# A change to a kernel

A Trainium2 kernel in raw Bass. Each change is traced through the code before it is run; then its result is given, and at the end why.

## The inputs

From the reference program:

~~~python
D_MODEL = 1024
BATCH = 1
SEQ = 1024
DEPTH = 1
MEM_LEN = 256
D_MIX = D_MODEL
GLA_WIDTH = D_MIX // 2
GLA_HEADS = 4
GLA_DV = GLA_WIDTH // GLA_HEADS
GLA_DK = GLA_DV // 2
GLA_KEY_WIDTH = GLA_HEADS * GLA_DK
GATE_RANK = 16
GATE_TAU = 16.0
CHUNK = 64
CONV_WIDTH = D_MIX - GLA_WIDTH
CONV_KERNEL = 31
IN_SIZES = (GLA_KEY_WIDTH, GLA_KEY_WIDTH, GLA_WIDTH, GLA_WIDTH, GATE_RANK, GATE_RANK, 2 * CONV_WIDTH)
IN_WIDTH = sum(IN_SIZES)
XATTN_HEADS = 4
XATTN_DH = D_MODEL // XATTN_HEADS
N_EXPERTS = 32
TOP_K = 4
D_FF_EXPERT = D_MODEL
SWIGLU_ALPHA = 1.702
SWIGLU_LIMIT = 7.0
MOE_BLOCK = 128
RMS_EPS = 1e-6
LN_EPS = 1e-5
kernel_name = "hybrid_gla_conformer_moe_encoder"
_drawn_inputs = setup_inputs
def setup_inputs(seed: int = 0) -> dict:
    key = jax.random.key(seed)
    ks = jax.random.split(key, 32)
    f32 = jnp.float32
    nrm = lambda k, shape, s: jax.random.normal(k, shape, f32) * s
    L = DEPTH
    return {
        "x": nrm(ks[0], (BATCH, SEQ, D_MODEL), 1.0),
        "mem": nrm(ks[1], (BATCH, MEM_LEN, D_MODEL), 1.0),
        "norm_mix_g": 1.0 + nrm(ks[2], (L, D_MODEL), 0.02),
        "w_in": nrm(ks[3], (L, D_MODEL, IN_WIDTH), D_MODEL ** -0.5),
        "gate_w2_fwd": nrm(ks[4], (L, GATE_RANK, GLA_KEY_WIDTH), GATE_RANK ** -0.5),
        "gate_b_fwd": nrm(ks[5], (L, GLA_KEY_WIDTH), 0.1),
        "gate_w2_bwd": nrm(ks[6], (L, GATE_RANK, GLA_KEY_WIDTH), GATE_RANK ** -0.5),
        "gate_b_bwd": nrm(ks[7], (L, GLA_KEY_WIDTH), 0.1),
        "gla_norm_g": 1.0 + nrm(ks[8], (L, GLA_DV), 0.02),
        "conv_w": nrm(ks[9], (L, CONV_KERNEL, CONV_WIDTH), CONV_KERNEL ** -0.5),
        "conv_b": nrm(ks[10], (L, CONV_WIDTH), 0.02),
        "conv_ln_g": 1.0 + nrm(ks[11], (L, CONV_WIDTH), 0.02),
        "conv_ln_b": nrm(ks[12], (L, CONV_WIDTH), 0.02),
        "w_out": nrm(ks[13], (L, D_MIX, D_MODEL), D_MIX ** -0.5),
        "norm_xattn_g": 1.0 + nrm(ks[14], (L, D_MODEL), 0.02),
        "norm_mem_g": 1.0 + nrm(ks[15], (L, D_MODEL), 0.02),
        "xattn_wq": nrm(ks[16], (L, D_MODEL, D_MODEL), D_MODEL ** -0.5),
        "xattn_wk": nrm(ks[17], (L, D_MODEL, D_MODEL), D_MODEL ** -0.5),
        "xattn_wv": nrm(ks[18], (L, D_MODEL, D_MODEL), D_MODEL ** -0.5),
        "xattn_wo": nrm(ks[19], (L, D_MODEL, D_MODEL), D_MODEL ** -0.5),
        "norm_ffn_g": 1.0 + nrm(ks[20], (L, D_MODEL), 0.02),
        "router_w": nrm(ks[21], (L, D_MODEL, N_EXPERTS), D_MODEL ** -0.5),
        "router_b": nrm(ks[22], (L, N_EXPERTS), 0.01),
        "exp_w_up": nrm(ks[23], (L, N_EXPERTS, D_MODEL, 2 * D_FF_EXPERT), D_MODEL ** -0.5),
        "exp_b_up": nrm(ks[24], (L, N_EXPERTS, 2 * D_FF_EXPERT), 0.02),
        "exp_w_down": nrm(ks[25], (L, N_EXPERTS, D_FF_EXPERT, D_MODEL), D_FF_EXPERT ** -0.5),
        "exp_b_down": nrm(ks[26], (L, N_EXPERTS, D_MODEL), 0.02),
        "final_norm_g": 1.0 + nrm(ks[27], (D_MODEL,), 0.02),
    }
def setup_inputs(seed=0):
    import zlib
    import numpy as np
    out = dict(_drawn_inputs(seed))
    spreads = {}
    factors = {'norm_xattn_g': 4.807,
     'norm_mem_g': 3.534,
     'exp_b_up': 5.799,
     'exp_b_down': 17.812,
     'final_norm_g': 9.719,
     'norm_ffn_g': 3.727,
     'router_b': 6.42}
    for name, (base, spread) in spreads.items():
        noise = np.random.default_rng([zlib.crc32(name.encode()), seed]).standard_normal(out[name].shape)
        drawn = base * np.exp(spread * noise) if base else spread * noise
        out[name] = __import__('jax').numpy.asarray(drawn.astype(out[name].dtype))
    for name, factor in factors.items():
        out[name] = (out[name] * factor).astype(out[name].dtype)
    return out
~~~

## The kernel

This version passes the check below. Parts that the changes do not touch are left out, as marked.

~~~python
from contextlib import ExitStack
import concourse.bass as bass
from concourse import mybir
F = mybir.dt.float32
FR = mybir.dt.float32r
BF = mybir.dt.bfloat16
I32 = mybir.dt.int32
U32 = mybir.dt.uint32
U8 = mybir.dt.uint8
ALU = mybir.AluOpType
ACT = mybir.ActivationFunctionType
X = mybir.AxisListType.X
P = 128
S = 1024
D = 1024
KT = D // P
TT = S // P
# ... lines 18 to 28 left out
XDH = D // XH
E = 32
TOPK = 4
FF = 1024
ALPHA, LIMIT = 1.702, 7.0
RMS_EPS, LN_EPS = 1e-6, 1e-5
Q0, K0, V0, R0 = 0, GK, 2 * GK, 2 * GK + GW
# ... lines 36 to 45 stand in the diff
BASE = 16512
def build(nc, A):
    with ExitStack() as ctx:
        def sb(name, shape, dt, kib):
            return nc.alloc_sbuf_tensor_at(name, shape, dt, offset=BASE + int(kib * KIB))
        def sem(name):
            return ctx.enter_context(nc.semaphore(name))
        arena = ctx.enter_context(nc.sbuf_tensor("arena", [P, 212800], U8))
        assert arena is not None
        PS = ctx.enter_context(nc.psum_tensor("PS", [P, 8, 512], F))
# ... lines 56 to 63 left out
        EX = sb("EX", [P, 2, S], F, 48)
# ... lines 65 to 68 left out
        xres = sb("xres", [P, TT, D], F, 64)
# ... lines 70 to 105 left out
        ones = sb("ones", [P, P], F, 197.5)
        before = sb("before", [P, P], F, 198)
        masks = sb("masks", [P, 7, P], U8, 198.5)
        W2 = sb("W2", [2 * RANK, 2, GK], F, 199.5)
        PV = sb("PV", [P, 64], F, 201.5)
        CWT = sb("CWT", [P, TAPS * CT], F, 201.75)
        ngb = sb("ngb", [P, GDV], F, 202.25)
        st8 = sb("st8", [P, 4, 32], F, 202.75)
# ... lines 114 to 119 left out
        pid = sb("pid", [P, 8], F, 205.5)
        iot = sb("iot", [P, P], F, 206)
# ... lines 122 to 127 left out
        IX = sb("IX", [P, TT, 8], U32, 107.25)
        IXf = sb("IXf", [P, TT, 8], F, 107.5)
        gsum = sb("gsum", [P, 2, TT], F, 107.75)
        OH = sb("OH", [P, TT, TOPK, E], F, 108)
        M = sb("M", [P, TT, E], F, 112)
# ... lines 133 to 142 stand in the diff
        di = sb("di", [P, 3, TT * TOPK], I32, 141)
        df = sb("df", [P, 3, TT * TOPK], F, 141.5)
        Mb = sb("Mb", [P, TT, E], BF, 142)
        onesb = sb("onesb", [P, P], BF, 142.5)
        beforeb = sb("beforeb", [P, P], BF, 142.75)
# ... lines 148 to 157 stand in the diff
        pmi = sb("pmi", [P, 2], I32, 200.6875)
        SEL = sb("SEL", [P, P], BF, 200.75)
        vt = sb("vt", [P, 4, NV], F, 201)
        NRAW, NSPL = 4, 4
        raw = sb("raw", [P, NRAW, 4, 512], F, 0)
# ... lines 163 to 168 left out
        xs = sb("xs", [P, 2, D], F, 160)
        glu = sb("glu", [P, 2, 512], F, 168)
        sgm = sb("sgm", [P, 2, 512], F, 172)
# ... lines 172 to 183 stand in the diff
        s_w2z = sem("w2_zeroed")
        s_pvt = sem("vectors_transposed")
# ... lines 186 to 218 left out
        s_rpar, s_ffg, s_h3s = sem("router_loaded"), sem("final_gain_loaded"), sem("h3_stored")
        s_h3e, s_lgp, s_lg, s_top, s_rt = (
            sem(n) for n in ("h3_turned_out", "logit_product", "logits", "top8", "routing_step"))
        s_gx, s_rk, s_rg, s_oh, s_tm, s_gdt, s_gde, s_bd, s_bdr = (
            sem(n) for n in ("gate_exp", "rank_product", "r_gated", "row_onehot", "token_map_product",
                             "gates_turned", "gates_turned_out", "bias_down_product", "bias_down_added"))
        s_bup, s_tab, s_rmi = sem("bias_parts"), sem("tables_ready"), sem("partition_ids")
        s_raw = [sem(f"expert_chunk_loaded{i}") for i in range(NRAW)]
        s_whi, s_wlv, s_wlp, s_wmm = (sem(n) for n in ("chunk_hi", "chunk_lo_by_vector", "chunk_lo_by_pool",
                                                       "chunk_multiplied"))
        s_idx, s_xsl, s_xt, s_xhi, s_xlo = (sem(n) for n in ("index_column", "tokens_gathered", "tokens_turned",
                                                             "tokens_hi", "tokens_lo"))
        s_bsel, s_g, s_upr, s_sg, s_hid, s_ht, s_hhi, s_hlo = (
# ... lines 232 to 240 stand in the diff
        mem_in = A["mem"][0].rearrange("(t p) d -> p t d", p=P)
        out_v = A["out"][0].rearrange("(t p) d -> p t d", p=P)
# ... lines 243 to 262 left out
        GM, ZB, CB, LG_, LB = 0, 8, 12, 16, 20
# ... lines 264 to 270 left out
        def wait_lo(eng, t, c):
            if c % 3 == 0:
                eng.wait_ge(s_wlp, 4 * t + (c - 3) // 3)
            else:
                eng.wait_ge(s_wlv, 8 * t + (c - 3) - (c - 3) // 3)
        def wait_raw(eng, t, c):
            eng.wait_ge(s_raw[chunk_slot(c, NRAW)], 16 * 12 // NRAW * t + 16 * ((c - 4) // NRAW + 1))
# ... lines 278 to 281 left out
        def _(sp):
            sp.dma_start(mem_tm[:], mem_in).then_inc(norms["m"]["loaded"], 16)
            for i in range(4):
                sp.dma_start(xres[:, 2 * i:2 * i + 2, :], x_in[:, 2 * i:2 * i + 2, :]).then_inc(s_xld[i], 16)
            for g, (w, c0) in enumerate(chunks):
                if 2 <= g < N_IN + NR:
                    last = used[min(g, N_IN + 1) - 2]
                    sp.wait_ge(s_mm[last[0]], last[1])
                elif g >= NR:
                    sp.wait_ge(s_mm[used[g - NR][0]], used[g - NR][1])
                sp.dma_start(ring[:, slot_of[g]], w[:, c0:c0 + 256].rearrange("(k p) n -> p k n", p=P)
# ... lines 293 to 299 stand in the diff
                    sp.dma_start(xres[:], x_in).then_inc(s_xre, 16)
            for t in range(TT):
                sp.wait_ge(norms["z"]["scaled"], t + 1)
                sp.dma_start(h3_dram[P * t:P * (t + 1), :], h3[:, t, :]).then_inc(s_h3s, 16)
            def load_chunk(t, c, e_up, e_dn, fresh=False):
                if not fresh:
                    wait_lo(sp, t, c - NRAW)
                if e_dn is None or c < 8:
                    j = c - 4 if e_dn is None and c >= 4 else c
                    w, e, col = w_up, e_up, UPCOL[j // 2]
                else:
                    j = c - 8
                    w, e, col = w_dn, e_dn, 512 * (j // 2)
                src = w[bass.ds(e, 1), 512 * (j % 2):512 * (j % 2 + 1), col:col + 512]
                sp.dma_start(raw[:, chunk_slot(c, NRAW)], src.rearrange("e (k p) n -> p (e k) n", p=P)
                             ).then_inc(s_raw[chunk_slot(c, NRAW)], 16)
            def expert(t):
                return sp.value_load(VT[0:1, 0, bass.ds(t, 1)], min_val=0, max_val=E - 1)
# ... lines 318 to 325 stand in the diff
                with sp.If(t <= used_):
                    eu, ed, en = expert(t), expert(t - 1), expert(t + 1)
                    for c in range(3, 12):
                        load_chunk(t, c, eu, ed)
                    for c in range(3):
                        load_chunk(t + 1, c, en, ed)
            wait_lo(sp, used_ + 1, 1)
# ... lines 333 to 338 stand in the diff
            for i in range(2):
                sp.wait_ge(s_out[i], 16 * TT // 2)
        @block.gpsimd
        def _(pool):
            nc.gpsimd.memset(ones[:], 1.0).then_inc(s_const, 1)
            nc.gpsimd.memset(W2[:], 0.0).then_inc(s_w2z, 1)
            pool.wait_ge(s_const, 1)
            nc.gpsimd.affine_select(out=ident[:], in_=ones[:], compare_op=ALU.is_equal, fill=0.0, base=0,
                                    pattern=[[-1, P]], channel_multiplier=1).then_inc(s_const, 1)
            nc.gpsimd.affine_select(out=before[:], in_=ones[:], compare_op=ALU.is_gt, fill=0.0, base=0,
# ... lines 349 to 355 stand in the diff
            for c in range(CT):
                nc.gpsimd.memset(u_pad[:, c, 0:PAD], 0.0).then_inc(s_pad, 1)
                nc.gpsimd.memset(u_pad[:, c, PAD + S:UW], 0.0).then_inc(s_pad, 1)
            def w_in_lo(c):
                pool.wait_ge(s_dhi, c + 1)
                nc.gpsimd.tensor_tensor(wiL[:, slot_of[c]], ring[:, slot_of[c]], wiH[c % 2][:].bitcast(F),
                                        ALU.subtract).then_inc(s_dlp, 1)
# ... lines 363 to 384 left out
            for i in (1, 0):
                pool.wait_ge(s_yh, 2 - i)
                two = slice(2 * i, 2 * i + 2)
                nc.gpsimd.tensor_tensor(yL[:, two, :], yT[:, two, :], yH[i][:].bitcast(F), ALU.subtract
# ... lines 389 to 392 left out
                w_out_lo(c)
# ... lines 394 to 399 stand in the diff
            def part(ins):
# ... lines 401 to 406 left out
            for rows in (b1, b2):
                part(nc.gpsimd.tensor_tensor(bstage[rows, :], bstage[rows, :], bup[rows, :], ALU.subtract))
            for rows in (b1, b2):
                part(nc.gpsimd.tensor_copy(bup[rows, :], bstage[rows, :]))
            part(nc.gpsimd.tensor_tensor(bstage[b2, :], bstage[b2, :], bup[b2, :], ALU.subtract))
            part(nc.gpsimd.tensor_copy(bup[b2, :], bstage[b2, :]))
# ... lines 413 to 426 stand in the diff
                                        whi[:, chunk_slot(c, NSPL), :].bitcast(F), ALU.subtract
                                        ).then_inc(s_wlp, 1)
# ... lines 429 to 435 stand in the diff
            pool.wait_ge(s_xt, 1)
# ... lines 437 to 439 left out
            pool.wait_ge(s_xt, 2)
# ... lines 441 to 446 stand in the diff
                        lo_by_pool(t, c)
                    pool.wait_ge(s_xt, t + 2)
# ... lines 449 to 464 stand in the diff
            act.dma_start(gmb[:], A["norm_mix_g"][0].partition_broadcast(P)).then_inc(s_gmb, 16)
# ... lines 466 to 473 left out
            def norm_stats(n, src, tiles):
                N = norms[n]
                for t in range(tiles):
# ... lines 477 to 486 left out
                    nc.scalar.activation(sig[:], src[:, t, :], ACT.Square,
                                         accum_out=st8[:, 0, t:t + 1]).then_inc(N["stats_by_scalar"], 1)
                act.wait_ge(N["stats_by_vector"], 1)
                nc.scalar.activation(st8[:, 2, 0:tiles], st8[:, 1, 0:tiles], ACT.Sqrt).then_inc(N["stats_by_scalar"], 1)
# ... lines 491 to 497 left out
            def drain_memory(groups):
                for n in groups:
                    d = drain("mem", n)
                    dst = kx[:, n, :] if n < 8 else vx[:, n % 2, 256 * ((n - 8) // 2):256 * ((n - 8) // 2 + 1)]
                    nc.scalar.copy(dst, PS[:, 4 + n % 4, 0:256]).then_inc(d, 1)
# ... lines 503 to 507 left out
            def split_w_in(c):
# ... lines 509 to 511 left out
                nc.scalar.copy(wiH[c % 2][:], ring[:, slot_of[c]]).then_inc(s_dhi, 1)
# ... lines 513 to 519 left out
            for th in range(2):
# ... lines 521 to 523 left out
                nc.scalar.copy(gT[:, 512 * th:512 * (th + 1)], PS[0:2 * RANK, n % 8, :]).then_inc(d, 1)
# ... lines 525 to 569 left out
            for c in range(CT):
                act.wait_ge(s_lnv, 12 + c)
                act.wait_ge(s_lnp, 4)
                nc.scalar.activation(o_gla[:, 2 * c:2 * c + 2, :], yT[:, c, :].rearrange("p (a b) -> p a b", a=2),
                                     ACT.Identity, bias=PV[:, LB + c:LB + c + 1],
                                     scale=PV[:, LG_ + c:LG_ + c + 1]).then_inc(s_lna, 1)
            for c in range(CT):
                act.wait_ge(s_lna, 6 + c)
                nc.scalar.activation(yT[:, c, :], yT[:, c, :], ACT.Sigmoid, bias=PV[:, LB + c:LB + c + 1],
                                     scale=PV[:, LG_ + c:LG_ + c + 1]).then_inc(s_lna, 1)
# ... lines 580 to 589 left out
            for p in range(2):
# ... lines 591 to 620 left out
                for n in range(16):
# ... lines 622 to 624 left out
                    nc.scalar.activation(sig[:, P * (n % 8):P * (n % 8 + 1)], PS[:, n % 4, 0:P], ACT.Square,
                                         accum_out=st8[:, 0, GH * w + h:GH * w + h + 1]).then_inc(s_osq, 1)
                    nc.scalar.copy(o_gla[:, w, GDV * h:GDV * (h + 1)], PS[:, n % 4, 0:P]).then_inc(s_oe, 1)
            act.wait_ge(s_ov, 1)
            nc.scalar.activation(st8[:, 2, :], st8[:, 1, :], ACT.Sqrt).then_inc(s_oa, 1)
            split_y(0)
            for b in range(2):
                for c in range(CT):
                    n = 2 * c + b
                    act.wait_ge(s_at, CT * b + c + 1)
                    nc.scalar.copy(aH[:, c, 512 * b:512 * (b + 1)], PS[:, n, :]).then_inc(s_ae, 1)
# ... lines 636 to 640 left out
            def split_wq(c):
# ... lines 642 to 646 left out
                nc.scalar.copy(wqH[c % 2][:], ring[:, slot_of[g_q + c]]).then_inc(s_dhi, 1)
# ... lines 648 to 656 left out
            for n in range(16):
                d = drain("q", n)
                nc.scalar.copy(qxT[:, n // 2, 512 * (n % 2):512 * (n % 2 + 1)], bank_groups(n)).then_inc(d, 1)
# ... lines 660 to 667 left out
            def split_wo(c):
# ... lines 669 to 671 left out
                nc.scalar.copy(woH[c % 2][:], ring[:, slot_of[g_o + c]]).then_inc(s_dhi, 1)
            split_wo(0)
            for h in range(XH):
                for t in range(TT):
# ... lines 676 to 679 left out
                    nc.scalar.activation(pr[:, n % 4, :], score_bank(n), ACT.Exp, bias=smx[:, n % 4, 1:2],
                                         scale=XDH ** -0.5, accum_out=smx[:, n % 4, 2:3]).then_inc(s_pe, 1)
# ... lines 682 to 709 left out
            nc.scalar.activation(Gt[:], Gt[:], ACT.Exp).then_inc(s_gx, 1)
            for b in range(2):
                act.wait_ge(s_gdt, b + 1)
                nc.scalar.copy(GDT[:, 512 * b:512 * (b + 1)], PS[0:E, b, :]).then_inc(s_gde, 1)
            def split_hi(t, c, first=False):
                wait_raw(act, t, c)
                if not first:
# ... lines 717 to 723 stand in the diff
                    for i in range(2):
                        ins = nc.scalar.copy(hi[:, b, 4 * i:4 * i + 4, :].rearrange("p k c -> p (k c)"),
# ... lines 726 to 738 left out
            def expert_sigmoid(t, i, both):
                def one(blocks):
                    act.wait_ge(s_g, 2 * t + i + 1)
                    nc.scalar.activation(sgm[:, 0:blocks, :], glu[:, 0:blocks, :], ACT.Sigmoid, scale=ALPHA
# ... lines 743 to 746 left out
                    one(1)
# ... lines 748 to 765 stand in the diff
            nc.scalar.copy(smx[:, 0, 1:2], st8[:, 0, 0:1]).then_inc(s_yev, 1)
            tokens_hi(0)
            both0 = two_blocks(0)
            for c in range(4, 9):
                split_hi(0, c, first=c < 4 + NSPL)
# ... lines 771 to 779 left out
            with act.Fori(1, NVIS + 1) as t:
                with act.If(t <= used_):
# ... lines 782 to 796 left out
                    split_hi(t + 1, 1)
# ... lines 798 to 811 stand in the diff
            nc.vector.tensor_tensor(xor[:], xor[:], mtmp[:].bitcast(I32), ALU.bitwise_xor).then_inc(s_mask, 1)
            for l, s in enumerate(LEVELS):
                dve.wait_ge(s_mask, 2 * l + 1)
                nc.vector.tensor_scalar(mtmp[:], xor[:], float(2 * s), None, ALU.is_lt).then_inc(s_mask, 1)
# ... lines 816 to 822 left out
            def norm_scale(n, src, tiles, g, dst):
                N = norms[n]
                dve.wait_ge(N["stats_by_scalar"], tiles)
                nc.vector.tensor_scalar(st8[:, 1, 0:tiles], st8[:, 0, 0:tiles], 1.0 / D, RMS_EPS,
                                        ALU.mult, ALU.add).then_inc(N["stats_by_vector"], 1)
                dve.wait_ge(N["stats_by_scalar"], tiles + 1)
                nc.vector.reciprocal(st8[:, 3, 0:tiles], st8[:, 2, 0:tiles]).then_inc(N["stats_by_vector"], 1)
# ... lines 830 to 847 left out
            def split_norm(n, gain, gain_loaded, low_part):
# ... lines 849 to 853 left out
                nc.vector.reciprocal(st8[:, 3, 0:TT], st8[:, 2, 0:TT]).then_inc(N["stats_by_vector"], 1)
# ... lines 855 to 919 left out
            for p in range(2):
# ... lines 921 to 933 left out
                for d, dst in ((0, Bf), (1, Rb)):
                    for w in range(TT):
                        nc.vector.tensor_tensor_scan(out=dst[:, P * w:P * (w + 1)], data0=ones[:],
                                                     data1=EX[:, d, P * w:P * (w + 1)], initial=0.0,
# ... lines 938 to 1067 left out
            def wo_lo(c):
                dve.wait_ge(s_dhi, N_IN + 8 + c + 1)
                nc.vector.tensor_tensor(woL[c % 2][:], ring[:, slot_of[len(chunks) - 4 + c]], woH[c % 2][:].bitcast(F),
                                        ALU.subtract).then_inc(s_dlv, 1)
            def xout_lo(h):
                for b in range(4):
                    dve.wait_ge(s_ax, 4 * h + b + 1)
                    k, cols = 2 * h + b // 2, slice(512 * (b % 2), 512 * (b % 2 + 1))
                    nc.vector.tensor_tensor(oxL[:, k, cols], PS[:, 4 + b, :], oxH[:, k, cols].bitcast(F),
                                            ALU.subtract).then_inc(s_axl, 1)
            wo_lo(0)
            def normalise(n):
                m = smx[:, n % 4, :]
                dve.wait_ge(s_pe, n + 1)
                nc.vector.reciprocal(m[:, 3:4], m[:, 2:3]).then_inc(s_sv, 1)
# ... lines 1083 to 1085 left out
            for h in range(XH):
                for t in range(TT):
# ... lines 1088 to 1092 left out
                    nc.vector.reduce_max(m[:, 0:1], score_bank(n), X).then_inc(s_sv, 1)
# ... lines 1094 to 1109 left out
            nc.vector.reciprocal(st8[:, 3, 0:TT], st8[:, 2, 0:TT]).then_inc(N["stats_by_vector"], 1)
            dve.wait_ge(N["stats_by_vector"], 2)
            dve.wait_ge(s_rpar, 3 * 16)
            def logits(t):
                dve.wait_ge(s_lgp, t + 1)
                nc.vector.tensor_tensor(LG[:, t, :], PS[:, 4 + t % 2, 0:E], rbb[:], ALU.add).then_inc(s_lg, 1)
# ... lines 1116 to 1130 left out
            def step(ins):
                nonlocal rt
                rt += 1
                ins.then_inc(s_rt, 1)
                dve.wait_ge(s_rt, rt)
# ... lines 1136 to 1150 left out
            tA = tmpA[:, 0:TT * TOPK * E].rearrange("p (t k e) -> p t k e", t=TT, k=TOPK)
            for k in range(TOPK):
                step(nc.vector.tensor_tensor(tA[:, :, k, :], OH[:, :, k, :],
                                             Gt[:, :, k:k + 1].broadcast_to([P, TT, E]), ALU.mult))
# ... lines 1155 to 1196 stand in the diff
            tB = tmpA[:, 0:NV * E].rearrange("p (v e) -> p v e", e=E)
# ... lines 1198 to 1224 stand in the diff
            for t in range(TT):
                for b in range(2):
                    n = 2 * t + b
                    dve.wait_ge(s_bd, n + 1)
                    xh = xres[:, t, 512 * b:512 * (b + 1)]
                    nc.vector.tensor_tensor(xh, xh, PS[:, n % 4, :], ALU.add).then_inc(s_bdr, 1)
            dve.wait_ge(s_bdr, 2 * TT)
            def lo_by_vector(t, c):
                dve.wait_ge(s_whi, 12 * t + c - 3)
                nc.vector.tensor_tensor(wlo[:, chunk_slot(c, NSPL), :], raw[:, chunk_slot(c, NRAW), :],
# ... lines 1235 to 1241 stand in the diff
                for b in range(blocks):
                    for i in range(2):
                        ins = nc.vector.tensor_tensor(flat(lo, b, i), PS[:, 4 + 2 * b + i, :],
                                                      flat(hi, b, i).bitcast(F), ALU.subtract)
# ... lines 1246 to 1291 left out
            used_ = dve.value_load(usedb[0:1, 0:1], min_val=1, max_val=NVIS)
# ... lines 1293 to 1310 left out
            with dve.Fori(1, NVIS + 1) as t:
                with dve.If(t <= used_):
# ... lines 1313 to 1325 left out
                    tokens_lo(t + 1)
                    lo_by_vector(t + 1, 1)
# ... lines 1328 to 1357 stand in the diff
            pe.wait_ge(s_const, 2)
            pe.wait_ge(s_par, 10 * 16)
# ... lines 1360 to 1605 left out
            for t in range(TT):
# ... lines 1607 to 1614 left out
                if t:
# ... lines 1616 to 1622 stand in the diff
                for j in range(t):
# ... lines 1624 to 1634 left out
            def down_bias(i):
                if i >= 4:
                    pe.wait_ge(s_bdr, i - 3)
# ... lines 1638 to 1642 left out
            for i in range(4):
# ... lines 1644 to 1652 stand in the diff
                down_bias(i)
# ... lines 1654 to 1660 stand in the diff
                        ins = pe.transpose(PS[:, 4 + 2 * b + k // 4, P * (k % 4):P * (k % 4 + 1)],
                                           src[:, b, P * k:P * (k + 1)], ident[:])
# ... lines 1663 to 1686 left out
            def up(t, both, c0):
                def all_groups(blocks):
                    for i in range(4):
                        if i < 2:
                            if c0 == 0:
                                pe.wait_ge(s_yev, 2 * t - 1 + i)
# ... lines 1693 to 1722 left out
            used_ = pe.value_load(usedb[0:1, 0:1], min_val=1, max_val=NVIS)
# ... lines 1724 to 1756 left out
~~~

## The check

Each version is built for the chip and then run in the instruction-level simulator with its race detector on. The run must end, and the outputs must be finite and agree with the reference within bounds. A version can fail by a data race, a semaphore race, a deadlock, NaN or inf, wrong values, a read of memory that it has not written, or a refusal by the build. The simulator fills memory that was never written with NaN and refuses most reads of bytes that still belong to an earlier tile.

## Change 1, to the kernel above

~~~diff
--- before.py
+++ after.py
@@ -36,10 +36,9 @@
 G0 = R0 + GW
 A0 = G0 + 2 * RANK
 B0 = A0 + CW_
-NBLK = (S * TOPK + E * (P - 1) + P - 1) // P
-NB = 66
 NVIS = (S * TOPK + E * (2 * P - 1)) // (2 * P)
 NV = NVIS + 3
+NB = 2 * NV
 RT_M, RT_GD = 9, 17
 LEVELS = [64, 32, 16, 8, 4, 2, 1]
 KIB = 1024
@@ -133,10 +132,10 @@
         slot0 = sb("slot0", [P, TT, E], F, 113)
         ex1 = sb("ex1", [P, 8, E], F, 114)
         exi = sb("exi", [P, 2, E], I32, 115)
-        tmpA = sb("tmpA", [P, NB * E], F, 116)
+        tmpA = sb("tmpA", [P, NV * E], F, 116)
         tmpC = sb("tmpC", [P, NV * E], F, 168)
         rowhot = sb("rowhot", [P, 2, TOPK, P], F, 125)
-        blkhot = sb("blkhot", [P, TT * TOPK, NB], F, 175)
+        blkhot = sb("blkhot", [P, 2, TOPK, 2, NB], F, 175)
         GD = sb("GD", [P, TT, E], F, 132)
         GDT = sb("GDT", [E, S], F, 133)
         bdn = sb("bdn", [E, D], F, 137)
@@ -148,10 +147,13 @@
         gfb = sb("gfb", [P, D], F, 189)
         bstage = sb("bstage", [P, 2 * FF], F, 152)
         Gt = sb("Gt", [P, TT, TOPK], F, 198.5)
-        rowof = sb("rowof", [P, TT * TOPK], U32, 198.75)
-        TM = sb("TM", [P, NB], U32, 199)
+        row_gate = sb("row_gate", [P, NB], F, 204.5)
+        TS = sb("TS", [P, NB], U32, 205)
+        TG = sb("TG", [P, NB], U32, 203.5)
+        pad_rows = sb("pad_rows", [P, NB], F, 204)
+        idxs = sb("idxs", [P, 2], U32, 198.75)
         EB = sb("EB", [P, NV], F, 199.375)
-        VT = sb("VT", [P, 3, NV], I32, 199.625)
+        VT = sb("VT", [P, 2, NV], I32, 199.625)
         usedb = sb("usedb", [P, 1], I32, 200.5)
         idxc = sb("idxc", [P, 2], U32, 200.5625)
         pmod = sb("pmod", [P, 2], F, 200.625)
@@ -172,12 +174,11 @@
         hid = sb("hid", [P, 2, FF], F, 176)
         bup = sb("bup", [P, 2 * FF], BF, 184)
         yb = sb("yb", [P, 2, D], F, 189)
-        yg = sb("yg", [P, 8, D], F, 0)
         fo = sb("fo", [P, 2, D], F, 32)
         fgb = sb("fgb", [P, D], F, 40)
         sqs = sb("sqs", [P, D], F, 44)
         h3_dram = nc.dram_tensor("h3_scratch", (S, D), F, kind="Internal").ap()
-        ys_dram = nc.dram_tensor("ys_scratch", ((NBLK + 1) * P, D), F, kind="Internal").ap()
+        acc_dram = nc.dram_tensor("acc_scratch", (S + 2 * P, D), F, kind="Internal").ap()
         s_par = sem("params_loaded")
         s_const = sem("constants_built")
         s_mask = sem("masks_built")
@@ -232,9 +233,10 @@
             sem(n) for n in ("bias_selector", "glu_clamped", "up_banks_read", "expert_sigmoid", "hidden",
                              "hidden_turned", "hidden_hi", "hidden_lo"))
         s_yev, s_yst = sem("rows_drained"), sem("rows_stored")
-        s_yg = [sem(f"rows_gathered{i}") for i in range(8)]
-        s_ac, s_fa, s_fv, s_fo = (sem(n) for n in ("row_added", "final_by_scalar", "final_by_vector",
-                                                   "final_scaled"))
+        s_acc, s_six, s_ybz = sem("residual_stored"), sem("scatter_index_column"), sem("rows_zeroed")
+        s_sum = [sem(f"sum_loaded{i}") for i in range(4)]
+        s_fa, s_fv, s_fr, s_fi, s_fo = (sem(n) for n in ("final_squares", "final_means", "final_roots", "final_inverses",
+                                                          "final_scaled"))
         w_in, w_out = A["w_in"][0], A["w_out"][0]
         wq, wk, wv, wo = (A[f"xattn_w{c}"][0] for c in "qkvo")
         x_in = A["x"][0].rearrange("(t p) d -> p t d", p=P)
@@ -293,7 +295,7 @@
                              ).then_inc(s_ring[slot_of[g]], 16)
                 if g == 18 + NR:
                     sp.wait_ge(s_const, 1)
-                    fresh_rows = ys_dram[S * TOPK:(NBLK + 1) * P, :].rearrange("(p b) (r c) -> p (b r) c", p=P, c=P)
+                    fresh_rows = acc_dram[S:S + 2 * P, :].rearrange("(p b) (r c) -> p (b r) c", p=P, c=P)
                     sp.dma_start(fresh_rows, ones[:].unsqueeze(1).broadcast_to(
                         [P, fresh_rows.shape[1], P])).then_inc(s_xre, 16)
                     sp.wait_ge(s_oe, 2 * 16)
@@ -318,8 +320,13 @@
             sp.wait_ge(s_tab, 1)
             used_ = sp.value_load(usedb[0:1, 0:1], min_val=1, max_val=NVIS)
             e0, e1 = expert(0), expert(1)
-            for c in range(4, 12):
-                load_chunk(0, c, e0, None, fresh=c < 4 + NRAW)
+            for c in range(4, 4 + NRAW):
+                load_chunk(0, c, e0, None, fresh=True)
+            for t in range(TT):
+                sp.wait_ge(s_bdr, 2 * (t + 1))
+                sp.dma_start(acc_dram[P * t:P * (t + 1), :], xres[:, t, :]).then_inc(s_acc, 16)
+            for c in range(4 + NRAW, 12):
+                load_chunk(0, c, e0, None)
             for c in range(3):
                 load_chunk(1, c, e1, None)
             with sp.Fori(1, NVIS + 1) as t:
@@ -333,6 +340,10 @@
             wait_lo(sp, used_ + 1, 2)
             wait_lo(sp, used_ + 1, 0)
             sp.dma_start(fgb[:], A["final_norm_g"].partition_broadcast(P)).then_inc(s_ffg, 16)
+            sp.wait_ge(s_yst, 32 * used_ + 32)
+            sums = acc_dram[0:S, :].rearrange("(t p) d -> p t d", p=P)
+            for i in range(4):
+                sp.dma_start(xres[:, 2 * i:2 * i + 2, :], sums[:, 2 * i:2 * i + 2, :]).then_inc(s_sum[i], 16)
             for t in range(TT):
                 sp.wait_ge(s_fo, t + 1)
                 sp.dma_start(out_v[:, t, :], fo[:, t % 2, :]).then_inc(s_out[t % 2], 16)
@@ -349,7 +360,7 @@
                                     pattern=[[1, P]], channel_multiplier=-1).then_inc(s_const, 1)
             nc.gpsimd.iota(xor[:], pattern=[[1, P]], base=0, channel_multiplier=0).then_inc(s_const, 1)
             nc.gpsimd.iota(mtmp[:].bitcast(I32), pattern=[[0, P]], base=0, channel_multiplier=1).then_inc(s_const, 1)
-            nc.gpsimd.iota(pid[:], pattern=[[P, 8]], base=0, channel_multiplier=1,
+            nc.gpsimd.iota(pid[:], pattern=[[P, 8]], base=1, channel_multiplier=1,
                            allow_small_or_imprecise_dtypes=True).then_inc(s_const, 1)
             nc.gpsimd.iota(iot[:], pattern=[[1, P]], base=0, channel_multiplier=0,
                            allow_small_or_imprecise_dtypes=True).then_inc(s_const, 1)
@@ -394,6 +405,8 @@
             pool.wait_ge(s_mm["o"], 32)
             nc.gpsimd.memset(onesb[:], 1.0).then_inc(s_rmi, 1)
             nc.gpsimd.tensor_copy(beforeb[:], before[:]).then_inc(s_rmi, 1)
+            nc.gpsimd.iota(pad_rows[:], pattern=[[0, NV], [P, 2]], base=S + 1, channel_multiplier=1,
+                           allow_small_or_imprecise_dtypes=True).then_inc(s_rmi, 1)
             pool.wait_ge(s_bld, 4 * 16)
             b0, b1, b2 = (slice(E * i, E * (i + 1)) for i in range(3))
             bp = 0
@@ -413,14 +426,26 @@
             pool.wait_ge(s_rt, 1)
             nc.gpsimd.iota(pmi[:], pattern=[[0, 2]], base=0, channel_multiplier=1).then_inc(s_rmi, 1)
             def index_columns(t):
-                b0 = pool.value_load(VT[0:1, 1, bass.ds(t, 1)], min_val=0, max_val=NBLK - 1)
-                nc.gpsimd.tensor_copy(idxc[:], TM[:, bass.ds(b0, 2)]).then_inc(s_idx, 1)
+                pool.wait_ge(s_tab, 1)
+                nc.gpsimd.tensor_copy(idxc[:], TG[:, bass.ds(2 * t, 2)]).then_inc(s_idx, 1)
                 pool.wait_ge(s_idx, t + 1)
             def gather():
                 for b in range(2):
                     nc.gpsimd.indirect_dma_start(xs[:, b, :], None, h3_dram,
                                                  bass.IndirectOffsetOnAxis(ap=idxc[:, b:b + 1], axis=0)
                                                  ).then_inc(s_xsl, 16)
+            def scatter(t, first=False):
+                if not first:
+                    pool.wait_ge(s_yev, 2 * t + 4)
+                    pool.wait_ge(s_yst, 32 * t + 32)
+                pool.wait_ge(s_tab, 1)
+                nc.gpsimd.tensor_copy(idxs[:], TS[:, bass.ds(2 * t, 2)]).then_inc(s_six, 1)
+                pool.wait_ge(s_acc, 16 * TT)
+                pool.wait_ge(s_six, 1 if first else t + 2)
+                nc.gpsimd.tensor_tensor(pmod[:, 0:1], pmod[:, 0:1], pmod[:, 1:2], ALU.max)
+                for b in range(2):
+                    nc.gpsimd.indirect_dma_start(acc_dram, bass.IndirectOffsetOnAxis(ap=idxs[:, b:b + 1], axis=0),
+                                                 yb[:, b, :], None, compute_op=ALU.add).then_inc(s_yst, 16)
             def lo_by_pool(t, c):
                 pool.wait_ge(s_whi, 12 * t + c - 3)
                 nc.gpsimd.tensor_tensor(wlo[:, chunk_slot(c, NSPL), :], raw[:, chunk_slot(c, NRAW), :],
@@ -429,7 +454,7 @@
             pool.wait_ge(s_tab, 1)
             pool.wait_ge(s_h3s, 16 * TT)
             used_ = pool.value_load(usedb[0:1, 0:1], min_val=1, max_val=NVIS)
-            nc.gpsimd.memset(yb[:], 0.0).then_inc(s_yst, 1)
+            nc.gpsimd.memset(yb[:], 0.0).then_inc(s_ybz, 1)
             index_columns(0)
             gather()
             lo_by_pool(0, 6)
@@ -441,6 +466,8 @@
             index_columns(2)
             lo_by_pool(1, 0)
             gather()
+            pool.wait_ge(s_ybz, 1)
+            scatter(NV - 1, first=True)
             with pool.Fori(1, NVIS + 1) as t:
                 with pool.If(t <= used_):
                     for c in (3, 6, 9):
@@ -449,16 +476,7 @@
                     index_columns(t + 2)
                     lo_by_pool(t + 1, 0)
                     gather()
-            pool.wait_ge(s_yst, 16 * used_ + 1)
-            wait_lo(pool, used_ + 1, 0)
-            wait_lo(pool, used_ + 1, 2)
-            nc.gpsimd.tensor_tensor(pmod[:, 0:1], pmod[:, 0:1], pmod[:, 1:2], ALU.mult)
-            for i in range(TT * TOPK):
-                if i >= 8:
-                    pool.wait_ge(s_ac, i - 7)
-                nc.gpsimd.indirect_dma_start(yg[:, i % 8, :], None, ys_dram[0:NBLK * P, :],
-                                             bass.IndirectOffsetOnAxis(ap=rowof[:, i:i + 1], axis=0)
-                                             ).then_inc(s_yg[i % 8], 16)
+                    scatter(t - 1)
         @block.scalar
         def _(act):
             act.wait_ge(s_w2z, 1)
@@ -717,7 +735,7 @@
                     wait_multiplied(act, t, c - NSPL)
                 nc.scalar.copy(whi[:, chunk_slot(c, NSPL), :], raw[:, chunk_slot(c, NRAW), :]).then_inc(s_whi, 1)
             def two_blocks(t):
-                return act.value_load(VT[0:1, 2, bass.ds(t, 1)], min_val=0, max_val=1)
+                return act.value_load(VT[0:1, 1, bass.ds(t, 1)], min_val=0, max_val=1)
             def turned_hi(turned, t, hi, blocks, done):
                 act.wait_ge(turned, t + 1)
                 for b in range(blocks):
@@ -748,18 +766,15 @@
             def drain_rows(t, i, both):
                 def one(blocks):
                     wait_multiplied(act, t, 9 + 2 * i)
-                    act.wait_ge(s_yst, 16 * t - 15)
+                    act.wait_ge(s_yst, 32 * t)
                     for b in range(blocks):
-                        ins = nc.scalar.copy(yb[:, b, 512 * i:512 * (i + 1)], PS[:, 2 * i + b, :])
+                        ins = nc.scalar.activation(yb[:, b, 512 * i:512 * (i + 1)], PS[:, 2 * i + b, :], ACT.Identity,
+                                                   scale=row_gate[:, bass.ds(2 * t - 2 + b, 1)])
                     ins.then_inc(s_yev, 1)
                 with act.If(both >= 1):
                     one(2)
                 with act.Else():
                     one(1)
-            def store_rows(t):
-                b0 = act.value_load(VT[0:1, 1, bass.ds(t, 1)], min_val=0, max_val=NBLK - 1)
-                act.dma_start(ys_dram[bass.ds(b0 * P, 2 * P), :].rearrange("(b p) d -> p b d", p=P), yb[:]
-                              ).then_inc(s_yst, 16)
             act.wait_ge(s_tab, 1)
             used_ = act.value_load(usedb[0:1, 0:1], min_val=1, max_val=NVIS)
             nc.scalar.copy(smx[:, 0, 0:1], st8[:, 0, 0:1]).then_inc(s_yev, 1)
@@ -798,14 +813,18 @@
                     drain_rows(t, 1, both_last)
                     hidden_hi(t, both)
                     split_hi(t + 1, 2)
-                    act.wait_ge(s_yev, 2 * t + 2)
-                    store_rows(t - 1)
+            def root_by_scalar(t):
+                act.wait_ge(s_fv, t + 1)
+                nc.scalar.activation(st8[:, 2, t:t + 1], st8[:, 1, t:t + 1], ACT.Sqrt).then_inc(s_fr, 1)
             for t in range(TT):
-                act.wait_ge(s_ac, TOPK * (t + 1))
+                act.wait_ge(s_sum[t // 2], 16)
+                if t:
+                    act.wait_ge(s_fa, t)
                 nc.scalar.activation(sqs[:], xres[:, t, :], ACT.Square, accum_out=st8[:, 0, t:t + 1]
                                      ).then_inc(s_fa, 1)
-                act.wait_ge(s_fv, 2 * t + 1)
-                nc.scalar.activation(st8[:, 2, t:t + 1], st8[:, 1, t:t + 1], ACT.Sqrt).then_inc(s_fa, 1)
+                if t:
+                    root_by_scalar(t - 1)
+            root_by_scalar(TT - 1)
         @block.vector
         def _(dve):
             dve.wait_ge(s_const, 5)
@@ -1155,42 +1174,33 @@
             step(nc.vector.tensor_reduce(GD[:], tA.rearrange("p t k e -> p t e k"), X, ALU.add))
             assert rt == RT_GD
             dve.wait_ge(s_rk, 2)
-            nblk, pend, pstb, pst, nvis, vend, vst, first = (ex1[:, i, :] for i in range(8))
-            step(nc.vector.tensor_scalar(exi[:, 0, :], PS[:, 7, 0:E], float(P - 1), None, ALU.add))
-            step(nc.vector.tensor_scalar(exi[:, 1, :], exi[:, 0, :], 7, None, ALU.arith_shift_right))
-            step(nc.vector.tensor_copy(nblk, exi[:, 1, :]))
-            step(nc.vector.tensor_tensor_scan(out=pend, data0=ones[:, 0:E], data1=nblk, initial=0.0,
-                                              op0=ALU.mult, op1=ALU.add))
-            step(nc.vector.tensor_tensor(pstb, pend, nblk, ALU.subtract))
-            step(nc.vector.tensor_scalar(pst, pstb, float(P), None, ALU.mult))
-            step(nc.vector.tensor_scalar(exi[:, 0, :], exi[:, 1, :], 1.0, None, ALU.add))
-            step(nc.vector.tensor_scalar(exi[:, 1, :], exi[:, 0, :], 1, None, ALU.arith_shift_right))
+            pst, nvis, vend, vst, rows_end = (ex1[:, i, :] for i in range(5))
+            step(nc.vector.tensor_scalar(exi[:, 0, :], PS[:, 7, 0:E], float(2 * P - 1), None, ALU.add))
+            step(nc.vector.tensor_scalar(exi[:, 1, :], exi[:, 0, :], 8, None, ALU.arith_shift_right))
             step(nc.vector.tensor_copy(nvis, exi[:, 1, :]))
             step(nc.vector.tensor_tensor_scan(out=vend, data0=ones[:, 0:E], data1=nvis, initial=0.0,
                                               op0=ALU.mult, op1=ALU.add))
             step(nc.vector.tensor_tensor(vst, vend, nvis, ALU.subtract))
-            step(nc.vector.scalar_tensor_tensor(out=first, in0=vst, scalar=-2.0, in1=pstb, op0=ALU.mult,
-                                                op1=ALU.add))
+            step(nc.vector.tensor_scalar(pst, vst, float(2 * P), None, ALU.mult))
+            step(nc.vector.tensor_tensor(rows_end, PS[:, 7, 0:E], pst, ALU.add))
             step(nc.vector.tensor_tensor(slot0[:], PS[:, 6, 0:TT * E].rearrange("p (t e) -> p t e", e=E),
                                          pst.unsqueeze(1).broadcast_to([P, TT, E]), ALU.add))
             for k in range(TOPK):
                 step(nc.vector.tensor_tensor(tA[:, :, k, :], OH[:, :, k, :], slot0[:], ALU.mult))
             step(nc.vector.tensor_reduce(df[:, 0, :], tA.rearrange("p t k e -> p (t k) e"), X, ALU.add))
-            step(nc.vector.tensor_copy(rowof[:], df[:, 0, :]))
             step(nc.vector.tensor_copy(di[:, 0, :], df[:, 0, :]))
             step(nc.vector.tensor_scalar(di[:, 1, :], di[:, 0, :], 7, None, ALU.arith_shift_right))
             step(nc.vector.tensor_scalar(di[:, 2, :], di[:, 0, :], P - 1, None, ALU.bitwise_and))
             step(nc.vector.tensor_copy(df[:, 1:3, :], di[:, 1:3, :]))
-            step(nc.vector.tensor_tensor(blkhot[:], iot[:, 0:NB].unsqueeze(1).broadcast_to([P, TT * TOPK, NB]),
-                                         df[:, 1, :].unsqueeze(2).broadcast_to([P, TT * TOPK, NB]), ALU.is_equal))
-            nc.vector.tensor_tensor(blkhot[:].rearrange("p (t k) b -> p t (k b)", t=TT),
-                                    blkhot[:].rearrange("p (t k) b -> p t (k b)", t=TT),
-                                    pid[:].unsqueeze(2).broadcast_to([P, TT, TOPK * NB]), ALU.mult
-                                    ).then_inc(s_oh, 1)
             for t in range(TT):
                 ks = slice(TOPK * t, TOPK * (t + 1))
                 if t >= 2:
                     dve.wait_ge(s_tm, t - 1)
+                ids, gates = blkhot[:, t % 2, :, 0, :], blkhot[:, t % 2, :, 1, :]
+                step(nc.vector.tensor_tensor(ids, iot[:, 0:NB].unsqueeze(1).broadcast_to([P, TOPK, NB]),
+                                             df[:, 1, ks].unsqueeze(2).broadcast_to([P, TOPK, NB]), ALU.is_equal))
+                step(nc.vector.tensor_tensor(gates, ids, Gt[:, t, :].unsqueeze(2).broadcast_to([P, TOPK, NB]), ALU.mult))
+                nc.vector.tensor_scalar(ids, ids, pid[:, t:t + 1], None, ALU.mult).then_inc(s_oh, 1)
                 nc.vector.tensor_tensor(rowhot[:, t % 2], iot[:].unsqueeze(1).broadcast_to([P, TOPK, P]),
                                         df[:, 2, ks].unsqueeze(2).broadcast_to([P, TOPK, P]),
                                         ALU.is_equal).then_inc(s_oh, 1)
@@ -1198,27 +1208,30 @@
             visit = iot[:, 0:NV]
             over_v = lambda ap: ap.unsqueeze(1).broadcast_to([P, NV, E])
             over_e = lambda ap: ap.unsqueeze(2).broadcast_to([P, NV, E])
-            ve, vb, vp, v2 = (vt[:, i, :] for i in range(4))
+            ve, vb, v2 = (vt[:, i, :] for i in range(3))
             step(nc.vector.tensor_tensor(tB, over_v(vend), over_e(visit), ALU.is_le))
             step(nc.vector.tensor_reduce(ve, tB, X, ALU.add))
             step(nc.vector.tensor_scalar(ve, ve, float(E - 1), None, ALU.min))
             tC = tmpC[:, 0:NV * E].rearrange("p (v e) -> p v e", e=E)
             step(nc.vector.tensor_tensor(tC, over_v(iot[:, 0:E]), over_e(ve), ALU.is_equal))
-            for src, dst_ in ((first, vb), (pend, vp)):
-                step(nc.vector.tensor_tensor(tB, tC, over_v(src), ALU.mult))
-                step(nc.vector.tensor_reduce(dst_, tB, X, ALU.add))
-            step(nc.vector.scalar_tensor_tensor(out=vb, in0=visit, scalar=2.0, in1=vb, op0=ALU.mult, op1=ALU.add))
-            step(nc.vector.scalar_tensor_tensor(out=v2, in0=vb, scalar=1.0, in1=vp, op0=ALU.add, op1=ALU.is_lt))
-            step(nc.vector.tensor_scalar(vb, vb, float(NBLK - 1), None, ALU.min))
-            step(nc.vector.tensor_copy(VT[:, 0:2, :], vt[:, 0:2, :]))
-            step(nc.vector.tensor_copy(VT[:, 2, :], v2))
+            step(nc.vector.tensor_tensor(tB, tC, over_v(rows_end), ALU.mult))
+            step(nc.vector.tensor_reduce(vb, tB, X, ALU.add))
+            step(nc.vector.scalar_tensor_tensor(out=vb, in0=visit, scalar=-2.0 * P, in1=vb, op0=ALU.mult, op1=ALU.add))
+            step(nc.vector.tensor_scalar(v2, vb, float(P), None, ALU.is_gt))
+            step(nc.vector.tensor_copy(VT[:, 0, :], ve))
+            step(nc.vector.tensor_copy(VT[:, 1, :], v2))
             step(nc.vector.tensor_copy(usedb[:], vend[:, E - 1:E]))
-            dve.wait_ge(s_rmi, 3)
+            dve.wait_ge(s_rmi, 4)
             step(nc.vector.tensor_scalar(pmi[:, 0:1], pmi[:, 0:1], E - 1, None, ALU.bitwise_and))
             step(nc.vector.tensor_copy(pmod[:, 0:1], pmi[:, 0:1]))
             step(nc.vector.tensor_scalar(EB[:], ve, pmod[:, 0:1], None, ALU.is_equal))
             dve.wait_ge(s_tm, TT)
-            step(nc.vector.tensor_copy(TM[:], PS[:, 4, 0:NB]))
+            step(nc.vector.scalar_tensor_tensor(out=pad_rows[:], in0=PS[:, 4, 0:NB], scalar=0.0, in1=pad_rows[:],
+                                                op0=ALU.is_equal, op1=ALU.mult))
+            step(nc.vector.scalar_tensor_tensor(out=TS[:], in0=PS[:, 4, 0:NB], scalar=-1.0, in1=pad_rows[:],
+                                                op0=ALU.add, op1=ALU.add))
+            step(nc.vector.tensor_scalar(TG[:], TS[:], float(S - 1), None, ALU.min))
+            step(nc.vector.tensor_copy(row_gate[:], PS[:, 4, NB:2 * NB]))
             def bias_selector(t):
                 nc.vector.tensor_scalar(SEL[:], ones[:], EB[:, bass.ds(t, 1)], None, ALU.mult).then_inc(s_bsel, 1)
             nc.vector.tensor_copy(pmod[:, 1:2], pmod[:, 0:1]).then_inc(s_tab, 1)
@@ -1235,7 +1248,7 @@
                                         whi[:, chunk_slot(c, NSPL), :].bitcast(F), ALU.subtract
                                         ).then_inc(s_wlv, 1)
             def two_blocks(t):
-                return dve.value_load(VT[0:1, 2, bass.ds(t, 1)], min_val=0, max_val=1)
+                return dve.value_load(VT[0:1, 1, bass.ds(t, 1)], min_val=0, max_val=1)
             def turned_lo(t, split, hi, lo, blocks, done):
                 dve.wait_ge(split, t + 1)
                 flat = lambda ap, b, i: ap[:, b, 4 * i:4 * i + 4, :].rearrange("p k c -> p (k c)")
@@ -1328,30 +1341,20 @@
                     hidden_lo(t, both)
                     lo_by_vector(t + 1, 2)
             def final(t):
-                dve.wait_ge(s_fv, 2 * t + 2)
+                dve.wait_ge(s_fr, t + 1)
+                nc.vector.reciprocal(st8[:, 3, t:t + 1], st8[:, 2, t:t + 1]).then_inc(s_fi, 1)
+                dve.wait_ge(s_fi, t + 1)
                 if t >= 2:
                     dve.wait_ge(s_out[t % 2], 16 * (t // 2))
                 nc.vector.scalar_tensor_tensor(out=fo[:, t % 2, :], in0=xres[:, t, :], scalar=st8[:, 3, t:t + 1],
                                                in1=fgb[:], op0=ALU.mult, op1=ALU.mult).then_inc(s_fo, 1)
-            def root(t):
-                dve.wait_ge(s_fa, 2 * t + 1)
+            dve.wait_ge(s_ffg, 16)
+            for t in range(TT):
+                dve.wait_ge(s_fa, t + 1)
                 nc.vector.tensor_scalar(st8[:, 1, t:t + 1], st8[:, 0, t:t + 1], 1.0 / D, RMS_EPS, ALU.mult,
                                         ALU.add).then_inc(s_fv, 1)
-                dve.wait_ge(s_fa, 2 * t + 2)
-                nc.vector.reciprocal(st8[:, 3, t:t + 1], st8[:, 2, t:t + 1]).then_inc(s_fv, 1)
-            dve.wait_ge(s_ffg, 16)
-            for t in range(TT):
-                for k in range(TOPK):
-                    i = TOPK * t + k
-                    dve.wait_ge(s_yg[i % 8], 16 * (i // 8 + 1))
-                    if k:
-                        dve.wait_ge(s_ac, i)
-                    nc.vector.scalar_tensor_tensor(out=xres[:, t, :], in0=yg[:, i % 8, :], scalar=Gt[:, t, k:k + 1],
-                                                   in1=xres[:, t, :], op0=ALU.mult, op1=ALU.add).then_inc(s_ac, 1)
                 if t:
-                    root(t - 1)
                     final(t - 1)
-            root(TT - 1)
             final(TT - 1)
         @block.tensor
         def _(pe):
@@ -1616,7 +1619,7 @@
                     router(t - 1)
             router(TT - 1)
             pe.wait_ge(s_rt, RT_M)
-            pe.wait_ge(s_rmi, 2)
+            pe.wait_ge(s_rmi, 3)
             for t in range(TT):
                 o = PS[:, 6, E * t:E * (t + 1)]
                 ins = pe.matmul(o, beforeb[:], Mb[:, t, :], start=True, stop=(t == 0))
@@ -1644,9 +1647,10 @@
                 down_bias(i)
             pe.wait_ge(s_lg, TT)
             for t in range(TT):
-                pe.wait_ge(s_oh, t + 2)
+                pe.wait_ge(s_oh, 2 * t + 2)
                 for k in range(TOPK):
-                    ins = pe.matmul(PS[:, 4, 0:NB], rowhot[:, t % 2, k, :], blkhot[:, TOPK * t + k, :],
+                    ins = pe.matmul(PS[:, 4, 0:2 * NB], rowhot[:, t % 2, k, :],
+                                    blkhot[:, t % 2, k].rearrange("p a b -> p (a b)"),
                                     start=(t == 0 and k == 0), stop=(t == TT - 1 and k == TOPK - 1))
                 ins.then_inc(s_tm, 1)
             for i in range(4, 2 * TT):
@@ -1654,7 +1658,7 @@
             pe.wait_ge(s_tab, 1)
             pe.wait_ge(s_bup, 8)
             def two_blocks(t):
-                return pe.value_load(VT[0:1, 2, bass.ds(t, 1)], min_val=0, max_val=1)
+                return pe.value_load(VT[0:1, 1, bass.ds(t, 1)], min_val=0, max_val=1)
             def turn(src, blocks, done):
                 for b in range(blocks):
                     for k in range(KT):
~~~

### Trace

1. The diff in order:
- Constants: `NBLK` goes and `NB = 2 * NV`.
- Buffers: `tmpA` and `blkhot` are resized. `rowof`, `TM` and `yg` go. `row_gate`, `TS`, `TG`, `pad_rows` and `idxs` are new, and `VT` has two planes.
- DRAM: `acc_dram` replaces `ys_dram`.
- Semaphores: `s_acc`, `s_six`, `s_ybz`, `s_sum`, `s_fr`, `s_fi` are new.
- SP: stores the residual after four raw chunks and reloads sums at the end.
- Pool: `pid` base 1, iota `pad_rows`, gather by `TG`, accumulating `scatter`.
- Scalar: gates rows in the drain, with `row_store` work removed and a new final chain.
- Vector: 256-row expert padding, ids and gates in `blkhot`, tables, new final.
- PE: new `s_rmi`, `s_oh` waits and a 2*NB wide product.

2. Sizes. `NVIS = (4096 + 8160) // 256 = 47`, NV = 50, NB = 100. The product covers 200 fp32 columns of bank 4, below 512. `tmpA` takes 6400 B, from 116 to 122.25 KiB; `tB` needs 1600 elements and `tA` 1024, so both fit. `tmpC` ends at 174.25, and `blkhot` (6400 B) runs 175 to 181.25, under `bup` at 184. `VT` ends near 200.02, before `usedb`. `TG` at 203.5, `pad_rows` at 204, `row_gate` at 204.5 and `TS` at 205 take 400 B each; `st8` ends at 203.25 and `pid` starts at 205.5. Tenants declared in lines 114 to 119 are not printed, so nothing can be charged there.

3. Do slots map correctly? `nvis` is (count + 255) >> 8, and `pst = 256 * vst`. A row is rank plus `pst`, at most below 12032, so its block is below 94 and fits `iot[:, 0:NB]`. Visit v owns columns 2v and 2v+1. `rows_end - 256 * visit` is the expert's remaining count, and `v2` tests it above 128. For count 300 the first visit sees 300 (two blocks) and the second 44 (one). Visits past the end take expert 31 and a nonpositive remainder, so 0. The mapping holds.

4. Are ids and pads right? `pid` is token + 1, so an occupied slot yields 1 to 1024 and an empty one 0. `pad_rows` at column 2v+b, partition p, is 1025 + 128b + p. `TS` becomes token for occupied slots and 1024 + 128b + p for empty ones, maximum 1279, the last row of `acc_dram`. `TG` clips to 1023, so a pad gathers a real row with gate 0. Each of the three table instructions has one PSUM tensor input at most. The iota's 50 x 2 pattern supplies the tile's 100 elements.

5. `blkhot` reuse. At t=0 `ids`, then `gates`, are closed by `step`, then `ids` is multiplied in place (`s_oh` 1), and `rowhot` gives 2; PE waits `2 * t + 2`. At t=2 Vector waits `s_tm` 1, which is the t=0 product over the same half. At t=7 PE waits 16, the final value. `Gt` was already used by `GD` before the loop. Sound.

6. `s_rmi`: `onesb` 1, `beforeb` 2, `pad_rows` 3, `pmi` 4. PE at 3 covers both bf16 tiles; Vector at 4 covers `pmi` and `pad_rows` before the in-place update. Bank 7 is read again for `rows_end`; after the products under `s_rk` PE writes banks 0 to 4 until `s_tab`, so bank 7 survives.

7. Can SP's residual stores deadlock? SP loads chunks 4 to 7 fresh, then waits `s_bdr` 2, 4, ... 16. Vector makes those adds after `s_tab` and before its `lo_by_vector` work, fed by `down_bias`, whose own wait is on `s_bdr`. Pool's wait for `s_acc` 128 comes after its preamble splits, whose chunks SP loads after the stores. No cycle appears.

8. Scatter counts. The first call uses columns 98 and 99, visit 49, wholly padding, with `yb` zeroed under `s_ybz`; `s_yst` reaches 32 and `s_six` 1. Two `smx` copies set `s_yev` to 2. Trip t=1: the drain waits `s_yst` 32, raises `s_yev` to 4, and reads gates 0 and 1. `scatter(0)` waits 4 and 32, then `s_six` 2. At t=2 the drain waits 64, and `scatter(1)` waits 6 and 64. At t=47 `scatter(46)` waits 96 and 1504, ending at 1536 = `32 * used_ + 32`, SP's wait. All waits on `s_yst` ask for the full total issued so far, so the two DMAs sharing it cannot satisfy one early.

9. Do accumulates collide? The Trainium skill's DMA page warns that repeated destinations in one scatter and overlapping accumulates lose additions. Within a block all tokens belong to one expert, and each token chooses it once; pads differ by p. Blocks b=0 and b=1 differ in tokens and in pad rows through `128 * b`. Successive visits are separated by the `s_yst` wait. So the danger is met by disjoint rows inside a visit and the semaphore between visits. Stale `yb[:, 1]` in a one-block visit goes only to pad rows and is finite.

10. First use of the rows. Rows 0 to 1023 are stored under `s_acc`, which Pool awaits. Pad rows are filled with ones by the `fresh_rows` DMA: 256 x 1024 viewed as [128, 16, 128]. It shares `s_xre` with the `xres` reload; its consumer's wait is not printed. The verdict takes nothing against it from that.

11. `idxs` is rewritten only after `s_yst` shows the previous scatter landed, and `s_six` covers the read. `idxc` is rewritten after `s_xt` t+2, when the previous gather has been turned. The extra `pmod` maximum is elementwise on the same partitions, hence the same Q7 core, and preserves its value. `row_gate` as a [P, 1] scale at a register offset is a legal pointer operand form; `EB` is used that way on Vector. Its write precedes `s_tab`, which Scalar awaits.

12. Pool now blocks at the trip's end on `s_yev` 2t+2. Scalar's `drain_rows(t, 1)` needs product (t, 11), whose low parts Pool already made at c=9, and `s_yst` 32t from the previous trip. Pool's next-trip splits are not needed for it. No cycle.

13. Tail. SP passes three `wait_lo` calls before `fgb`; `s_ffg` therefore also guards Vector's `fo`, and `s_sum`, issued later, guards `sqs`. Reloading `xres` follows `s_yst`, which follows Pool's `s_acc`, so the stores have read it. Scalar t=1: `s_fa` 1, square, then root(0) on `s_fv` 1. Vector t=1: `s_fa` 2, mean, then final(0) on `s_fr` 1. Final(7) gets `s_fr` 8 after `s_fv` 8. The chain ends.

14. No printed line gives a fault. The riskiest new access is the read-modify-write into `acc_dram`; `pool.wait_ge(s_yst, 32 * t + 32)` with the b-dependent pad rows closes it. Residual doubt lies in the unseen neighbours of the small tables and in how an indirect accumulate pair is tracked. The forecast is a pass.

Verdict before the run: it passes the check (chance of passing: 77 in 100).

### Result

The version was refused by the build.

~~~text
AssertionError: tensor_tensor on nc.gpsimd: max with in0 dt.float32, in1 dt.float32 and out dt.float32 has no Pool-engine datapath: with a floating-point out the Pool engine runs only pow, or add, subtract and mult on floating-point inputs (neuron-cc: NCC_IBIR766 "the Pool engine only supports pow/add/subtract/mult for float TensorTensor", or NCC_IXCG966 / NCC_IXCG083 when in0 is a 32- or 64-bit integer); use nc.vector.tensor_tensor
  line 1758, in kernel: build(nc, aps)
  line 352, in build: @block.gpsimd
  line 470, in _: scatter(NV - 1, first=True)
  line 445, in scatter: nc.gpsimd.tensor_tensor(pmod[:, 0:1], pmod[:, 0:1], pmod[:, 1:2], ALU.max)
~~~

## Trying a fix

The build refuses a `tensor_tensor` on `nc.gpsimd` with `max`, both inputs and output `float32`: with a floating-point output the Pool engine runs only `pow`, `add`, `subtract` and `mult`. The call chain goes through `scatter(NV - 1, first=True)` to the `pmod` line that the change added with `ALU.max`; the line it removed used the permitted `ALU.mult`. Every `scatter` call shares that line. Restoring the multiplication there would repeat it up to 48 times and let `pmod[:, 0:1]` grow without bound. Vector fills `pmod[:, 1:2]` with a copy of `pmod[:, 0:1]` under `s_tab`, which `scatter` awaits. The repair can be a supported Pool instruction at this place that leaves the value unchanged. `tensor_copy` from column 1 to column 0 does so. No other printed Pool instruction uses `ALU.max`.

~~~diff
--- before.py
+++ after.py
@@ -443,5 +443,5 @@
                 pool.wait_ge(s_acc, 16 * TT)
                 pool.wait_ge(s_six, 1 if first else t + 2)
-                nc.gpsimd.tensor_tensor(pmod[:, 0:1], pmod[:, 0:1], pmod[:, 1:2], ALU.max)
+                nc.gpsimd.tensor_copy(pmod[:, 0:1], pmod[:, 1:2])
                 for b in range(2):
                     nc.gpsimd.indirect_dma_start(acc_dram, bass.IndirectOffsetOnAxis(ap=idxs[:, b:b + 1], axis=0),
~~~

The kernel already builds fp32 `tensor_copy` on Pool, so the datapath refusal should go. Both `pmod` columns hold the same value, no semaphore count or space total changes, and the copy stays between the waits and the scatters. The build stopped before anything ran, so the accumulating scatter, the tables and the final chain remain untested. Those, and neighbours of the small buffers in left-out lines, carry most of the risk; a pass is still likelier. Chance of passing: 70 in 100.

The patched version passed the check.

The run confirms that with `tensor_copy` the version builds and passes in the simulator; it was not run on a chip. The patch cures the fault for the check, adds no order and gives up no part of the change. Two statements need correcting. Not all of `pmod[:, 0:1]` would "grow without bound": the entries whose value is 0 or 1 keep it. And the printed "fp32 `tensor_copy` on Pool" calls all convert from fp32 to bf16, so none of them showed an fp32 to fp32 copy being built.

## Why change 1 failed

The builder checks the operator and the dtypes of a Pool `tensor_tensor` together, and a combination that Pool cannot run stops the build whatever the semaphores and addresses are. The rule comes from the build's message. The kernel before the change kept to it: its printed Pool `tensor_tensor` calls use `ALU.subtract`, and the tail multiplied the two `pmod` columns once. The change moved that operation into `scatter` and changed its operator.

On a chip. The build refuses this version, so no program exists and nothing reaches a chip.

The trace in hindsight. Step 11 missed the fault. It said that the "`pmod` maximum is elementwise on the same partitions, hence the same Q7 core, and preserves its value". That settles value, but never asks whether Pool supports max on float32. The declaration of `pmod` as `F` and the operator were both printed, and max was the only new `tensor_tensor` operator among the printed Pool lines.

Step 14's "No printed line gives a fault" is false for the same reason: the line is printed in the diff. Step 1's "`row_store` work removed" misnames `store_rows`. Step 7 says that SP loads the chunks of Pool's preamble splits after the stores. That is false for `lo_by_pool(0, 6)`: chunk 6 is among the chunks 4 to 7 that SP loads before them. Step 12 gives Pool the low part behind product (t, 11), but by `wait_lo` Pool makes only those with `c % 3 == 0`, so chunk 9 is Pool's and chunk 11 is Vector's. Neither slip makes a cycle. The data race, ordering and index steps did not bear on the refusal, and the pass of the patched version is consistent with them.

To carry over. When a change adds or alters a Pool `tensor_tensor`, check the operator together with the dtypes of inputs and output: by this builder's message, a floating-point output admits only pow, or add, subtract and mult on floating-point inputs.
